# A change to a kernel

A Trainium2 kernel in Tile. Each change is traced through the code before it is run; then its result is given, and at the end why.

## The inputs

From the reference program:

~~~python
D_MODEL = 1024
BATCH = 1
SEQ = 1024
DEPTH = 2
CHUNK = 128
MLSTM_HEADS = 4
MLSTM_INNER = D_MODEL // 2
MLSTM_V = MLSTM_INNER // MLSTM_HEADS
MLSTM_QK = MLSTM_V // 2
RET_HEADS = 4
RET_INNER = D_MODEL // 2
RET_V = RET_INNER // RET_HEADS
RET_QK = RET_V // 2
ROPE_BASE = 10000.0
HYB_INNER = MLSTM_INNER + RET_INNER
HYB_SIZES = (MLSTM_HEADS * MLSTM_QK, MLSTM_HEADS * MLSTM_QK, MLSTM_INNER, MLSTM_HEADS, MLSTM_HEADS, MLSTM_INNER,
             RET_HEADS * RET_QK, RET_HEADS * RET_QK, RET_INNER, RET_INNER)
HYB_PROJ = sum(HYB_SIZES)
HYB_SPLITS = tuple(sum(HYB_SIZES[:i + 1]) for i in range(len(HYB_SIZES) - 1))
SSD_INNER = 2 * D_MODEL
SSD_HEADDIM = 64
SSD_HEADS = SSD_INNER // SSD_HEADDIM
SSD_GROUPS = 8
SSD_STATE = 128
SSD_CONV = 4
SSD_CONV_DIM = SSD_INNER + 2 * SSD_GROUPS * SSD_STATE
SSD_PROJ = SSD_INNER + SSD_CONV_DIM + SSD_HEADS
D_FF = 4 * D_MODEL
kernel_name = "hybrid_mlstm_retention_ssd_trunk"
F32 = jnp.float32
def setup_inputs(seed: int = 0) -> dict:
    key = jax.random.key(seed)
    ks = jax.random.split(key, 20)
    n_even = (DEPTH + 1) // 2
    n_odd = DEPTH // 2
    nrm = jax.random.normal
    dt = jnp.exp(jax.random.uniform(ks[11], (n_odd, SSD_HEADS)) * (math.log(0.1) - math.log(0.001)) + math.log(0.001))
    dt = jnp.maximum(dt, 1e-4)
    return {
        "x": nrm(ks[0], (BATCH, SEQ, D_MODEL), F32),
        "norm_mix_w": 1.0 + 0.02 * nrm(ks[1], (DEPTH, D_MODEL), F32),
        "norm_mlp_w": 1.0 + 0.02 * nrm(ks[2], (DEPTH, D_MODEL), F32),
        "hyb_w_in": nrm(ks[3], (n_even, D_MODEL, HYB_PROJ), F32) * D_MODEL ** -0.5,
        "mlstm_i_bias": 0.1 * nrm(ks[4], (n_even, MLSTM_HEADS), F32),
        "mlstm_f_bias": jnp.linspace(3.0, 6.0, MLSTM_HEADS, dtype=F32)[None, :] + 0.1 * nrm(ks[5], (n_even, MLSTM_HEADS), F32),
        "mlstm_norm_w": 1.0 + 0.02 * nrm(ks[6], (n_even, MLSTM_INNER), F32),
        "ret_norm_w": 1.0 + 0.02 * nrm(ks[7], (n_even, RET_INNER), F32),
        "hyb_w_out": nrm(ks[8], (n_even, HYB_INNER, D_MODEL), F32) * HYB_INNER ** -0.5,
        "ssd_w_in": nrm(ks[9], (n_odd, D_MODEL, SSD_PROJ), F32) * D_MODEL ** -0.5,
        "ssd_conv_w": nrm(ks[10], (n_odd, SSD_CONV, SSD_CONV_DIM), F32) * SSD_CONV ** -0.5,
        "ssd_conv_b": 0.02 * nrm(ks[12], (n_odd, SSD_CONV_DIM), F32),
        "ssd_dt_bias": dt + jnp.log(-jnp.expm1(-dt)),
        "ssd_a_log": jnp.log(jax.random.uniform(ks[13], (n_odd, SSD_HEADS), F32, 1.0, 16.0)),
        "ssd_d": 1.0 + 0.1 * nrm(ks[14], (n_odd, SSD_HEADS), F32),
        "ssd_norm_w": 1.0 + 0.02 * nrm(ks[15], (n_odd, SSD_INNER), F32),
        "ssd_w_out": nrm(ks[16], (n_odd, SSD_INNER, D_MODEL), F32) * SSD_INNER ** -0.5,
        "mlp_w1": nrm(ks[17], (DEPTH, D_MODEL, D_FF), F32) * D_MODEL ** -0.5,
        "mlp_w2": nrm(ks[18], (DEPTH, D_FF, D_MODEL), F32) * D_FF ** -0.5,
        "final_norm_w": 1.0 + 0.02 * nrm(ks[19], (D_MODEL,), F32),
    }
def setup_inputs(seed=0):
    import zlib
    import numpy as np
    out = dict(_drawn_inputs(seed))
    spreads = {}
    factors = {'mlstm_i_bias': 64.0,
     'mlstm_norm_w': 57.563,
     'ret_norm_w': 51.854,
     'ssd_conv_b': 3.848,
     'ssd_norm_w': 94.681,
     'final_norm_w': 23.293,
     'norm_mlp_w': 5.041}
    for name, (base, spread) in spreads.items():
        noise = np.random.default_rng([zlib.crc32(name.encode()), seed]).standard_normal(out[name].shape)
        drawn = base * np.exp(spread * noise) if base else spread * noise
        out[name] = __import__('jax').numpy.asarray(drawn.astype(out[name].dtype))
    for name, factor in factors.items():
        out[name] = (out[name] * factor).astype(out[name].dtype)
    return out
~~~

## The kernel

This version passes the check below. Parts that the changes do not touch are left out, as marked.

~~~python
import math
from contextlib import ExitStack
import concourse.bass as bass
import concourse.tile as tile
from concourse import mybir
from concourse.masks import make_identity
F32 = mybir.dt.float32
F32R = mybir.dt.float32r
AF = mybir.ActivationFunctionType
ALU = mybir.AluOpType
P = 128
T = 1024
D = 1024
FF = 4096
NCH = T // P
HALF = 512
CPH = HALF // P
NEG = -1.0e30
class Trunk:
    def __init__(self, ctx, tc):
        self.tc = tc
        self.nc = tc.nc
# ... lines 23 to 30 stand in the diff
        nc = self.nc
        self.h = self.per.tile([P, NCH, D], F32, name="h")
        self.uh = self.per.tile([P, 8, T], F32R, name="uh")
        self.ul = self.per.tile([P, 8, T], F32R, name="ul")
        self.ident = self.per.tile([P, P], F32, name="ident")
# ... lines 36 to 64 stand in the diff
        s = slice(half * HALF, (half + 1) * HALF)
        for k in range(8):
            for i, (a, u) in enumerate(((hi, self.uh), (hi, self.ul), (lo, self.uh))):
                self.nc.tensor.matmul(
                    ps, a[:, k], u[:, k, s], start=(k == 0 and i == 0), stop=(k == 7 and i == 2)
                )
        return ps
    def hid_tiles(self, pool):
        return [
            [
                pool.tile([P, HALF], F32R, name=f"hid{x}{kk}", tag=f"hid{x}{kk}")
                for kk in range(2)
            ]
            for x in range(2)
        ]
    def proj_out(self, hid, ws, c, evac):
        hh, hl = hid
        s = slice((c % CPH) * P, (c % CPH + 1) * P)
        for hf in range(2):
            n = slice(hf * HALF, (hf + 1) * HALF)
            ps = self.mm.tile([P, HALF], F32, name="mmps", tag="mm")
            for kk in range(2):
                hi, lo = ws[kk]
                for i, (a, w) in enumerate(((hh[kk], hi), (hh[kk], lo), (hl[kk], hi))):
                    self.nc.tensor.matmul(
                        ps, a[:, s], w[:, n], start=(kk == 0 and i == 0), stop=(kk == 1 and i == 2)
                    )
            evac(ps, c, n)
    def add_to_h(self, ps, c, n):
        self.nc.vector.tensor_add(self.h[:, c, n], self.h[:, c, n], ps)
    def rsqrt(self, x, n, scale, eps, tag):
        nc = self.nc
        v = self.sm.tile([P, n], F32, name="v" + tag, tag="v" + tag)
        nc.vector.tensor_scalar(v, x, scale, eps, op0=ALU.mult, op1=ALU.add)
        r = self.sm.tile([P, n], F32, name="r" + tag, tag="r" + tag)
        nc.gpsimd.tensor_tensor(r, v, self.mhalf[:, :n], op=ALU.pow)
        return r
    def load_norm_w(self, w):
        wb = self.per.tile([P, D], F32, name="wb", tag="wb")
        self.nc.sync.dma_start(wb, w.partition_broadcast(P))
        return wb
    def norm_chunk(self, pool, c, wb):
        nc = self.nc
        un = pool.tile([P, D], F32, name="un", tag="un")
        ss = self.sm.tile([P, 1], F32, name="ss", tag="ss")
        nc.scalar.activation(un, self.h[:, c], AF.Square, accum_out=ss)
        r = self.rsqrt(ss, 1, 1.0 / D, 1e-6, "n")
        nc.vector.scalar_tensor_tensor(un, self.h[:, c], r, wb, op0=ALU.mult, op1=ALU.mult)
        return un
    def norm_to_u(self, w):
        nc = self.nc
        wb = self.load_norm_w(w)
        with self.tc.tile_pool(name="norm", bufs=3) as pool:
            for c in range(NCH):
                un = self.norm_chunk(pool, c, wb)
                for q in range(2):
                    pt = self.sc.tile([P, 4, P], F32, name="scps", tag="sc")
                    for j in range(4):
                        k = q * 4 + j
                        nc.tensor.transpose(pt[:, j], un[:, k * P : (k + 1) * P], self.ident)
                    s = (slice(None), slice(q * 4, q * 4 + 4), slice(c * P, (c + 1) * P))
                    nc.scalar.copy(self.uh[s], pt)
# ... lines 127 to 139 stand in the diff
                        nc.scalar.activation(r, ps, AF.Relu)
                        q = tmp.tile([P, HALF], F32, name="sq", tag="sq")
                        nc.vector.tensor_mul(q, r, r)
# ... lines 143 to 151 stand in the diff
        nc.vector.scalar_tensor_tensor(d, x, -1.0, x, op0=ALU.mult, op1=ALU.max)
        nc.scalar.activation(e, d, AF.Exp, scale=-1.0)
        nc.vector.tensor_scalar_add(d, e, 2.0)
        nc.vector.reciprocal(d, d)
        nc.vector.tensor_mul(s, e, d)
        nc.vector.tensor_mul(s2, s, s)
        nc.vector.tensor_scalar_mul(p, s2, 1.0 / 15.0)
# ... lines 159 to 171 stand in the diff
            perm = C[:, 128:256]
            decay = C[:, 256:768].rearrange("p (h t) -> p h t", h=4)
            wq = C[:, 768:1024].rearrange("p (x t) -> p x t", x=2)
            wk_ret = C[:, 1024:1028]
            cdec = C[:, 1028:1030]
            nwr = one.tile([8, P], F32, name="hnwr")
            nc.sync.dma_start(nwr[0:4], m_norm_w.rearrange("(h p) -> h p", p=P))
            nc.sync.dma_start(nwr[4:8], r_norm_w.rearrange("(h p) -> h p", p=P))
            tp = self.sc.tile([P, HALF], F32, name="scps", tag="sc")
            nc.tensor.transpose(tp[:, 0:8], nwr, self.ident[0:8, 0:8])
            nw = one.tile([P, 8], F32, name="hnw")
# ... lines 183 to 202 stand in the diff
                            nc.scalar.copy(raw_t, ps)
                            pp = self.sc.tile([P, HALF], F32, name="scps", tag="sc")
                            nc.tensor.matmul(pp, perm, raw_t, start=True, stop=True)
                            nc.vector.tensor_mul(t, pp, rp[:, 1, s])
                            nc.vector.tensor_mul(raw_t, raw_t, rp[:, 0, s])
# ... lines 208 to 232 stand in the diff
                        nc.sync.dma_start(
                            nm[:, j], nmu_d[pair * 2 + j].partition_broadcast(P)
                        )
                    for j in range(2):
                        x = nm[:, j].rearrange("p (c t) -> p c t", t=P)
                        nc.vector.tensor_add(
                            x, x, mneg.unsqueeze(1).broadcast_to([P, NCH, P])
# ... lines 240 to 247 stand in the diff
                            nc.sync.dma_start(
                                scb[j * 64 : (j + 1) * 64],
                                sc_d[pair * 2 + j, half * HALF : (half + 1) * HALF].partition_broadcast(64),
                            )
                    for cc in range(CPH):
                        c = half * CPH + cc
                        s = slice(cc * P, (cc + 1) * P)
                        tr = self.sc.tile([P, 4, P], F32, name="scps", tag="sc")
                        for j, src in enumerate((kT, v0, v1)):
                            nc.tensor.transpose(tr[:, j], src[half][:, s], self.ident)
                        va = two.tile([P, 2, P + 1], F32, name="va", tag="va")
                        nc.scalar.copy(va[:, :, 0:P], tr[:, 1:3])
                        if ml:
                            nc.gpsimd.memset(va[:, :, P : P + 1], 1.0)
                        kw = two.tile([P, 2, 64], F32, name="kw", tag="kw")
                        if ml:
                            wkc = nat[:, 1, pair * 2 : pair * 2 + 2, c : c + 1]
                        else:
                            wkc = wk_ret[:, p2 * 2 : p2 * 2 + 2].unsqueeze(2)
# ... lines 267 to 271 left out
                        bank = [
                            self.sc.tile([P, HALF], F32, name="scps", tag="sc") for _ in range(2)
                        ]
                        for j in range(2):
                            r = slice(j * 64, (j + 1) * 64)
                            nc.tensor.matmul(
                                bank[j][:, 0:P], kT[half][r, s], qT[half][r, s], start=True, stop=True
                            )
                        pt = two.tile([P, 2, P], F32, name="pt", tag="pt")
                        for j in range(2):
                            if ml:
                                hd = pair * 2 + j
                                nc.scalar.activation(
# ... lines 285 to 287 left out
                                    bias=nat[:, 0, hd, c : c + 1],
                                )
                                nc.vector.tensor_mul(pt[:, j], pt[:, j], bank[j][:, 0:P])
                            else:
                                nc.vector.tensor_mul(
                                    pt[:, j], decay[:, p2 * 2 + j], bank[j][:, 0:P]
                                )
                        if c > 0:
                            qs = two.tile([P, P], F32, name="qs", tag="qs")
                            nc.vector.tensor_mul(
                                qs,
                                qT[half][:, s],
                                scb[:, s] if ml else wq[:, p2],
                            )
                        for j in range(2):
# ... lines 303 to 311 left out
                            nc.scalar.copy(num[:, cc, j, 0:W], av)
                        if c < NCH - 1:
                            dc = self.sc.tile([P, HALF], F32, name="scps", tag="sc")
# ... lines 315 to 319 left out
                            new = two.tile([P, P + 1], F32, name="state", tag="state")
                            if c == 0:
                                nc.vector.tensor_copy(new[:, 0:W], dc[:, 0:W])
                            else:
                                nc.vector.scalar_tensor_tensor(
                                    new[:, 0:W],
                                    state[:, 0:W],
                                    scb[:, cc * P + P - 1 : cc * P + P] if ml else cdec[:, p2 : p2 + 1],
                                    dc[:, 0:W],
                                    op0=ALU.mult,
                                    op1=ALU.add,
# ... lines 331 to 344 stand in the diff
                        else:
                            nc.vector.scalar_tensor_tensor(
                                gt, gt, nw[:, hd : hd + 1], ht, op0=ALU.mult, op1=ALU.mult
                            )
                        nc.scalar.copy(hid[0][j], gt)
# ... lines 350 to 381 stand in the diff
                )
                for h in range(4):
                    o = h * 8 + half * 4
# ... lines 385 to 391 stand in the diff
        nc.vector.scalar_tensor_tensor(fg, p, -2.0, fg, op0=ALU.mult, op1=ALU.add)
        nc.vector.tensor_tensor_scan(b, ones, fg, 0.0, op0=ALU.mult, op1=ALU.add)
        nc.vector.tensor_sub(e, ig, b)
        nc.vector.tensor_tensor_scan(mx, e, e, -3.0e38, op0=ALU.max, op1=ALU.max)
        last = one.tile([32, 2], F32, name="glast")
        nc.vector.tensor_copy(last[:, 0:1], b[:, P - 1 : P])
        nc.vector.tensor_copy(last[:, 1:2], mx[:, P - 1 : P])
        lastr = one.tile([4, 8, 2], F32, name="glastr")
        for h in range(4):
            nc.sync.dma_start(lastr[h : h + 1], last[h * 8 : (h + 1) * 8])
        mrow = one.tile([4, 9], F32, name="gmrow")
        nc.vector.memset(mrow[:, 0:1], 0.0)
        nc.vector.tensor_tensor_scan(
            mrow[:, 1:9], lastr[:, :, 1], lastr[:, :, 0], 0.0, op0=ALU.max, op1=ALU.add
        )
        mprev = one.tile([32, 1], F32, name="gmprev")
# ... lines 408 to 415 left out
        nc.scalar.activation(en, b, AF.Exp, scale=-1.0)
        nmu_d = tc.dram_tile([4, T], F32, name="nmu_d")
        sc_d = tc.dram_tile([4, T], F32, name="sc_d")
        for dst, src in ((nmu_d, nmu), (sc_d, scl)):
            nc.sync.dma_start(dst.rearrange("h (c t) -> (h c) t", t=P), src)
        nat = one.tile([P, 3, 4, NCH], F32, name="gnat")
        tp = self.sc.tile([P, 3, 32], F32, name="scps", tag="sc", padded_shape=[P, 16, 32])
        for j, src in enumerate((e, wk, en)):
            nc.tensor.transpose(tp[:, j], src, self.ident[0:32, 0:32])
        nc.vector.tensor_copy(nat.rearrange("p j h c -> p j (h c)"), tp)
        return nat, sc_d, nmu_d
    def headnorm(self, pool, num, nat, pair, half, ml):
        nc = self.nc
        st = pool.tile([P, CPH, 2, 6], F32, name="bst", tag="bst")
        mv = pool.tile([P, CPH, 2, 2], F32, name="bmv", tag="bmv")
        for cc in range(CPH):
            for j in range(2):
                nc.vector.bn_stats(st[:, cc, j], num[:, cc, j, 0:P])
                nc.vector.bn_aggr(mv[:, cc, j], st[:, cc, j])
        sc = pool.tile([P, CPH, 2], F32, name="hsc", tag="hsc")
        pw = self.mhalf[:, 0:8].rearrange("p (c h) -> p c h", c=CPH)
        if ml:
            r = pool.tile([P, CPH, 2], F32, name="hr", tag="hr")
            en = nat[:, 2, pair * 2 : pair * 2 + 2, half * CPH : (half + 1) * CPH]
            nc.vector.scalar_tensor_tensor(
                r, num[:, :, :, P], -1.0, en.rearrange("p h c -> p c h"), op0=ALU.mult, op1=ALU.max
            )
            nc.vector.tensor_max(r, r, num[:, :, :, P])
# ... lines 444 to 452 left out
        for cc in range(CPH):
            for j in range(2):
                nc.vector.tensor_scalar(
                    num[:, cc, j, 0:P],
                    num[:, cc, j, 0:P],
                    mv[:, cc, j, 0:1],
                    sc[:, cc, j : j + 1],
                    op0=ALU.subtract,
                    op1=ALU.mult,
                )
    def ssd(self, w_in, conv_w, conv_b, dt_bias, a_log, d_skip, norm_w, w_out, mask):
        nc, tc = self.nc, self.tc
# ... lines 465 to 477 stand in the diff
            nc.sync.dma_start(taps[:, 3 * P : 3 * P + 32], d_skip.partition_broadcast(P))
            tp = self.sc.tile([P, HALF], F32, name="scps", tag="sc")
            nc.tensor.transpose(tp[:, 0:P], taps[:, 0:P], self.ident)
            nc.tensor.transpose(tp[:, P : P + 32], taps[0:32, P : 2 * P], self.ident[0:32, 0:32])
            nc.tensor.transpose(
                tp[:, P + 32 : P + 48], taps[0:16, 2 * P : 3 * P], self.ident[0:16, 0:16]
            )
            nc.vector.tensor_scalar_mul(cw.rearrange("p k j -> p (k j)"), tp[:, 0 : P + 32], 0.5)
            nw = one.tile([P, 16], F32, name="snw")
            nc.vector.tensor_copy(nw, tp[:, P + 32 : P + 48])
            dsk = one.tile([P, 16], F32, name="dsk")
            for j in range(2):
                r = slice(j * 64, (j + 1) * 64)
                nc.vector.tensor_copy(
                    dsk[r], taps[r, 3 * P : 3 * P + 32].rearrange("p (t j) -> p t j", j=2)[:, :, j]
# ... lines 493 to 511 stand in the diff
                        else:
                            nc.gpsimd.tensor_copy(xr[:, 0:3], prev[:, HALF : HALF + 3])
                        nc.scalar.copy(xr[:, 3 : 3 + HALF], ps)
                        nc.scalar.activation(
                            t, ps, AF.Identity, scale=cw[:, 3, jt : jt + 1], bias=cw[:, 4, jt : jt + 1]
                        )
                        for k in range(3):
                            nc.vector.scalar_tensor_tensor(
                                t, xr[:, k : k + HALF], cw[:, k, jt : jt + 1], t, op0=ALU.mult, op1=ALU.add
                            )
                        th = two.tile([P, HALF], F32, name="th", tag="th", bufs=1)
                        nc.scalar.activation(th, t, AF.Tanh)
                        nc.vector.scalar_tensor_tensor(t, th, 1.0, t, op0=ALU.add, op1=ALU.mult)
# ... lines 525 to 542 stand in the diff
                for half in range(2):
                    o = half * HALF
                    eh = two.tile([P, 2, HALF], F32, name="eh", tag="eh", bufs=1)
                    for tl in range(2):
                        for j in range(2):
                            nc.sync.dma_start(
                                eh[j * 64 : (j + 1) * 64, tl],
                                ecs_d[g * 4 + tl * 2 + j, o : o + HALF].partition_broadcast(64),
                            )
                    cbp = self.sc.tile([P, CPH, P], F32, name="scps", tag="sc")
                    for cc in range(CPH):
                        s = slice(cc * P, (cc + 1) * P)
                        nc.tensor.matmul(
                            cbp[:, cc], bT[half][:, s], cT[half][:, s], start=True, stop=True
                        )
                    cb = two.tile([P, CPH, P], F32, name="cb", tag="cb", bufs=1)
                    nc.scalar.copy(cb, cbp)
                    y = (x0[half], x1[half])
                    for cc in range(CPH):
                        c = half * CPH + cc
                        s = slice(cc * P, (cc + 1) * P)
                        par, q = c % 2, c // 2
                        cb4 = two.tile([P, 4, P], F32, name="cb4", tag="cb4", bufs=3)
# ... lines 566 to 569 left out
                        for h in range(4):
                            nc.scalar.activation(
                                cb4[:, h], cb4[:, h], AF.Exp, bias=nat[:, 2, par, g * 4 + h, q : q + 1]
                            )
                        nc.vector.tensor_mul(
                            cb4, cb4, cb[:, cc].unsqueeze(1).broadcast_to([P, 4, P])
                        )
                        tr = self.sc.tile([P, 4, P], F32, name="scps", tag="sc")
                        for j, src in enumerate((x0, x1, bT)):
                            nc.tensor.transpose(tr[:, j], src[half][:, s], self.ident)
                        xn = tr[:, 0:2].rearrange("p a (h d) -> p (a h) d", h=2)
                        xd = two.tile([P, 4, 64], F32, name="xd", tag="xd")
                        nc.vector.tensor_mul(
                            xd, xn, nat[:, 0, par, hs, q : q + 1].broadcast_to([P, 4, 64])
# ... lines 584 to 590 left out
                        if c > 0:
                            for tl in range(2):
                                nc.tensor.matmul(
                                    yp[:, 2 + tl],
                                    state[:, tl * P : (tl + 1) * P],
                                    cT[half][:, s],
# ... lines 597 to 599 left out
                        if c < NCH - 1:
                            xw = two.tile([P, 4, 64], F32, name="xw", tag="xw")
                            nc.vector.tensor_mul(
                                xw, xn, nat[:, 1, par, hs, q : q + 1].broadcast_to([P, 4, 64])
                            )
                            bn = two.tile([P, P], F32, name="bn", tag="bn")
                            nc.scalar.copy(bn, tr[:, 2])
                            ds_ = self.sc.tile([P, HALF], F32, name="scps", tag="sc")
# ... lines 608 to 610 left out
                            new = two.tile([P, 256], F32, name="sst", tag="sst")
                            if c == 0:
                                nc.scalar.copy(new, ds_[:, 0:256])
# ... lines 614 to 622 left out
                        for tl in range(2):
                            nc.vector.scalar_tensor_tensor(
# ... lines 625 to 628 left out
                                op0=ALU.mult,
                                op1=ALU.add,
                            )
                            if c > 0:
# ... lines 633 to 660 stand in the diff
                            self.h[:, c, n],
                            ps,
                            r[:, c % CPH : c % CPH + 1],
                            self.h[:, c, n],
                            op0=ALU.mult,
                            op1=ALU.add,
                        )
                    for cc in range(CPH):
# ... lines 669 to 694 stand in the diff
        nc.sync.dma_start(x, d0.rearrange("h (q t) -> (h q) t", q=4))
        a = one.tile([P, 1], F32, name="da")
        al = one.tile([32, 5], F32, name="dal")
        nc.sync.dma_start(al[:, 4:5], a_log.unsqueeze(1))
        nc.vector.tensor_copy(al[:, 0:4], al[:, 4:5].broadcast_to([32, 4]))
        ad = tc.dram_tile([32, 4], F32, name="a_d")
# ... lines 701 to 707 stand in the diff
        nc.vector.scalar_tensor_tensor(dt, p, 2.0, x, op0=ALU.mult, op1=ALU.add)
        nc.vector.tensor_scalar(x, dt, a, -1.0, op0=ALU.mult, op1=ALU.mult)
        for j in range(2):
            s = slice(j * P, (j + 1) * P)
            nc.vector.tensor_tensor_scan(cs[:, s], one_t[:, s], x[:, s], 0.0, op0=ALU.mult, op1=ALU.add)
            nc.scalar.activation(
                te[:, s], cs[:, s], AF.Exp, scale=-1.0, bias=cs[:, (j + 1) * P - 1 : (j + 1) * P]
# ... lines 715 to 720 left out
        for dst, src in ((cs_d, cs), (ecs_d, ecs)):
            nc.sync.dma_start(dst.rearrange("h (q t) -> (h q) t", q=4), src)
        dec = one.tile([P, 32, NCH], F32, name="dec")
        dl = one.tile([P, 2], F32, name="dlast")
        nc.vector.tensor_copy(dl, ecs.rearrange("p (j t) -> p j t", j=2)[:, :, P - 1])
        dec_d = tc.dram_tile([32, NCH], F32, name="dec_d")
        nc.sync.dma_start(dec_d.rearrange("h (q j) -> (h q) j", q=4), dl)
        nc.sync.dma_start(dec, dec_d.partition_broadcast(P))
        nat = one.tile([P, 3, 2, 32, 4], F32, name="dnat")
        for j, src in enumerate((dt, te, ncs)):
            tp = self.sc.tile([P, 4, P], F32, name="scps", tag="sc")
            for par in range(2):
                nc.tensor.transpose(tp[:, par], src[:, par * P : (par + 1) * P], self.ident)
            nc.vector.tensor_copy(nat[:, j].rearrange("p a h q -> p a (h q)"), tp[:, 0:2])
        return nat, cs_d, ecs_d, dec
def trunk(ctx, tc, a, out, upto=99):
    k = Trunk(ctx, tc)
    nc = k.nc
    for c in range(NCH):
# ... lines 740 to 745 left out
    if upto > 1:
        k.norm_to_u(a["norm_mlp_w"][0])
        k.mlp(a["mlp_w1"][0], a["mlp_w2"][0])
# ... lines 749 to 753 left out
        )
    if upto > 3:
        k.norm_to_u(a["norm_mlp_w"][1])
        k.mlp(a["mlp_w1"][1], a["mlp_w2"][1])
    if upto > 4:
        wb = k.load_norm_w(a["final_norm_w"])
    fin = ctx.enter_context(tc.tile_pool(name="fin", bufs=3))
    for c in range(NCH):
        y = k.norm_chunk(fin, c, wb) if upto > 4 else k.h[:, c]
        nc.sync.dma_start(out[0, c * P : (c + 1) * P, :], y)
def shape_constants():
    import numpy as np
# ... lines 766 to 790 left out
_INS = [
    "x", "norm_mix_w", "norm_mlp_w", "hyb_w_in", "mlstm_i_bias", "mlstm_f_bias", "mlstm_norm_w",
    "ret_norm_w", "hyb_w_out", "ssd_w_in", "ssd_conv_w", "ssd_conv_b", "ssd_dt_bias", "ssd_a_log",
    "ssd_d", "ssd_norm_w", "ssd_w_out", "mlp_w1", "mlp_w2", "final_norm_w",
]
def kernel(**inputs):
# ... lines 797 to 803 left out
    for name, v in given.items():
        v = _np.ascontiguousarray(v)
        arrays[f"in_{name}_dram"] = v
        aps[name] = nc.dram_tensor(
            f"in_{name}_dram", v.shape, mybir.dt.from_np(v.dtype), kind="ExternalInput"
# ... lines 809 to 815 left out
~~~

## The check

Each version is built for the chip and then run in the instruction-level simulator with its race detector on. The run must end, and the outputs must be finite and agree with the reference within bounds. A version can fail by a data race, a semaphore race, a deadlock, NaN or inf, wrong values, a read of memory that it has not written, or a refusal by the build. The simulator fills memory that was never written with NaN and refuses most reads of bytes that still belong to an earlier tile. Tile gives a tile its slot at its first write; tiles of one tag take their slots in the order in which the code first writes them, while other ready work may be reordered; a deadlock over slots is found when the kernel is built. The race detector takes semaphore waits and drains, with what follows from them, as order. Queue order serves between TensorE's matmuls and transposes, except in the row-tile case below; on another engine it does not order a compute instruction's write after an earlier compute instruction's read, whatever the distance. It also counts as data races, when nothing orders them, two engines on one PSUM bank and 32-partition quadrant, reads included; two matmuls from different row tiles of one tiling mode into one bank and quadrant; and two Pool instructions in which different Q7 cores both read or both write the same 16 partitions, the cores being counted from each operand's start partition. A wait on an engine's compute instruction covers its earlier compute instructions. Most reads of SBUF or PSUM bytes last written under another tensor's name are refused, padding included.

## Change 1, to the kernel above

~~~diff
--- before.py
+++ after.py
@@ -23,8 +23,7 @@
         def pool(name, bufs, **kw):
             return ctx.enter_context(tc.tile_pool(name=name, bufs=bufs, **kw))
         self.per = pool("per", 1)
-        self.wraw = pool("wraw", 2)
-        self.wsp = pool("wsp", 4)
+        self.wsp = pool("wsp", 1)
         self.sm = pool("sm", 4)
         self.mm = pool("mm", 4, space=bass.MemoryType.PSUM)
         self.sc = pool("sc", 4, space=bass.MemoryType.PSUM)
@@ -36,29 +35,43 @@
         make_identity(nc, self.ident)
         self.mhalf = self.per.tile([P, 16], F32, name="mhalf")
         nc.vector.memset(self.mhalf, -0.5)
-    def load_in(self, w, cols):
-        raw = self.wraw.tile([P, 8, 256], F32, name="raw", tag="raw")
-        o = 0
-        for c0, n in cols:
-            self.nc.sync.dma_start(
-                raw[:, :, o : o + n], w[:, c0 : c0 + n].rearrange("(k p) m -> p k m", p=P)
+    def load_in(self, w, c0):
+        lo = self.wsp.tile([P, 8, P], F32, name="inlo", tag="inlo", bufs=3)
+        src = w[:, c0 : c0 + P].rearrange("(k p) m -> p k m", p=P)
+        self.nc.sync.dma_start(lo, src)
+        return lo
+    def split_in(self, lo):
+        hi = self.wsp.tile([P, 8, P], F32R, name="inhi", tag="inhi", bufs=2)
+        return self.split(hi, lo)
+    def load_out(self, w, r0, pool=None):
+        ws = []
+        for kk in range(2):
+            lo = (pool or self.wsp).tile([P, D], F32, name=f"outlo{kk}", tag=f"outlo{kk}", bufs=1)
+            self.nc.sync.dma_start(lo, w[r0 + kk * P : r0 + (kk + 1) * P, :])
+            ws.append(lo)
+        return ws
+    def split_out(self, ws, pool=None):
+        return [
+            self.split(
+                (pool or self.wsp).tile([P, D], F32R, name=f"outhi{kk}", tag=f"outhi{kk}", bufs=1), lo
             )
-            o += n
-        return raw
-    def load_out(self, w, r0):
-        raw = self.wraw.tile([P, 2, 1024], F32, name="raw", tag="raw")
-        self.nc.sync.dma_start(raw, w[r0 : r0 + 256, :].rearrange("(k p) m -> p k m", p=P))
-        return raw
-    def split(self, src, shape):
-        hi = self.wsp.tile([P] + shape, F32R, name="whi", tag="whi")
-        lo = self.wsp.tile([P] + shape, F32R, name="wlo", tag="wlo")
-        self.nc.scalar.copy(hi, src)
-        self.nc.vector.tensor_sub(lo, src, hi.bitcast(F32))
+            for kk, lo in enumerate(ws)
+        ]
+    def split(self, hi, lo):
+        self.nc.scalar.copy(hi, lo)
+        self.nc.vector.tensor_sub(lo.bitcast(F32R), lo, hi.bitcast(F32))
+        return hi, lo.bitcast(F32R)
+    def split_few(self, cols):
+        hi = self.wsp.tile([P, 8, P], F32R, name="inhi", tag="inhi", bufs=2)
+        lo = self.wsp.tile([P, 8, P], F32, name="inlo", tag="inlo", bufs=3)
+        self.nc.vector.memset(hi.bitcast(F32), 0.0)
+        self.nc.vector.memset(lo, 0.0)
+        lo = lo.bitcast(F32R)
+        for src, c in cols:
+            a, b = (t[:, :, c : c + src.shape[2]] for t in (hi, lo))
+            self.nc.scalar.copy(a, src)
+            self.nc.vector.tensor_sub(b, src, a.bitcast(F32))
         return hi, lo
-    def split_in(self, raw, j):
-        return self.split(raw[:, :, j * P : (j + 1) * P], [8, P])
-    def split_out(self, raw):
-        return [self.split(raw[:, kk], [1024]) for kk in range(2)]
     def proj_in(self, w, half):
         hi, lo = w
         ps = self.mm.tile([P, HALF], F32, name="mmps", tag="mm")
@@ -127,13 +140,17 @@
                     nc.vector.tensor_sub(self.ul[s], pt, self.uh[s].bitcast(F32))
     def mlp(self, w1, w2):
         nc = self.nc
-        with self.tc.tile_pool(name="mlp", bufs=2) as tmp:
-            for b in range(FF // 256):
-                raw1 = self.load_in(w1, [(b * 256, 256)])
-                raw2 = self.load_out(w2, b * 256)
-                hid = [self.hid_tiles(tmp) for half in range(2)]
+        nb = FF // 256
+        with ExitStack() as ctx:
+            tmp = ctx.enter_context(self.tc.tile_pool(name="mlp", bufs=2))
+            hp = [ctx.enter_context(self.tc.tile_pool(name=f"mlph{j}", bufs=2)) for j in range(2)]
+            wp = [self.wsp, ctx.enter_context(self.tc.tile_pool(name="mlpw", bufs=1))]
+            def hidden(b):
+                raw1 = [self.load_in(w1, b * 256 + m * P) for m in range(2)]
+                raw2 = self.load_out(w2, b * 256, wp[b % 2])
+                hid = [self.hid_tiles(hp[b % 2]) for half in range(2)]
                 for m in range(2):
-                    w = self.split_in(raw1, m)
+                    w = self.split_in(raw1[m])
                     for half in range(2):
                         ps = self.proj_in(w, half)
                         r = tmp.tile([P, HALF], F32, name="relu", tag="relu")
@@ -143,9 +160,18 @@
                         hi, lo = hid[half][0][m], hid[half][1][m]
                         nc.scalar.activation(hi, r, AF.Square)
                         nc.vector.tensor_sub(lo, q, hi.bitcast(F32))
-                ws = self.split_out(raw2)
-                for c in range(NCH):
-                    self.proj_out(hid[c // CPH], ws, c, self.add_to_h)
+                return hid, self.split_out(raw2, wp[b % 2])
+            def output(blocks, half):
+                for c in range(half * CPH, (half + 1) * CPH):
+                    for hid, ws in blocks:
+                        self.proj_out(hid[half], ws, c, self.add_to_h)
+            for b in range(nb - 2):
+                blk = hidden(b)
+                for half in range(2):
+                    output([blk], half)
+            blocks = [hidden(b) for b in (nb - 2, nb - 1)]
+            for half in range(2):
+                output(blocks, half)
     def half_softplus_neg_abs(self, t, x):
         nc = self.nc
         e, d, s, s2, p = t(), t(), t(), t(), t()
@@ -159,13 +185,13 @@
         for i in (13, 11, 9, 7, 5, 3):
             nc.vector.scalar_tensor_tensor(p, p, 1.0 / i, s2, op0=ALU.add, op1=ALU.mult)
         nc.vector.scalar_tensor_tensor(p, p, 1.0, s, op0=ALU.add, op1=ALU.mult)
-        return p
+        return p, [e, d, s, s2]
     def hybrid(self, w_in, i_bias, f_bias, m_norm_w, r_norm_w, w_out, consts, rope):
         nc, tc = self.nc, self.tc
         with ExitStack() as ctx:
             one = ctx.enter_context(tc.tile_pool(name="hy1", bufs=1))
             two = ctx.enter_context(tc.tile_pool(name="hy2", bufs=2))
-            act = ctx.enter_context(tc.tile_pool(name="hyact", bufs=18))
+            act = ctx.enter_context(tc.tile_pool(name="hyact", bufs=8))
             C = one.tile([P, consts.shape[1]], F32, name="hyc")
             nc.sync.dma_start(C, consts)
             mneg = C[:, 0:128]
@@ -183,20 +209,23 @@
             nc.vector.tensor_scalar_mul(nw, tp[:, 0:8], 0.5)
             rp = two.tile([P, 2, T], F32, name="rope", tag="wide", bufs=1)
             nc.sync.dma_start(rp, rope)
+            nat = None
             for pair in (2, 3, 0, 1):
                 ml = pair < 2
                 p2 = pair % 2
                 base = (0, 256, 512, 1032) if ml else (1544, 1800, 2056, 2568)
-                raw = self.load_in(w_in, [(base[0] + p2 * P, P), (base[1] + p2 * P, P)])
-                raws = [raw] + [self.load_in(w_in, [(base[x] + p2 * 256, 256)]) for x in (2, 3)]
-                raw_o = self.load_out(w_out, pair * 256)
+                cols = (
+                    [base[x] + p2 * P for x in (0, 1)]
+                    + [base[2] + p2 * 256 + x * P for x in (0, 1)]
+                    + [base[3] + p2 * 256 + x * P for x in (0, 1)]
+                )
                 tiles = []
-                for j in range(6):
-                    w = self.split_in(raws[j // 2], j % 2)
+                for j in range(4):
+                    w = self.split_in(self.load_in(w_in, cols[j]))
                     t2 = []
                     for half in range(2):
                         ps = self.proj_in(w, half)
-                        t = act.tile([P, HALF], F32, name="hact", tag="hact")
+                        t = act.tile([P, HALF], F32, name=f"hact{half}", tag=f"hact{half}")
                         s = slice(half * HALF, (half + 1) * HALF)
                         if j < 2 and not ml:
                             raw_t = two.tile([P, HALF], F32, name="rraw", tag="hrow")
@@ -208,25 +237,11 @@
                             nc.vector.tensor_add(t, t, raw_t)
                         elif j == 0:
                             nc.scalar.mul(t, ps, 0.125)
-                        elif j < 4:
+                        else:
                             nc.scalar.copy(t, ps)
-                        else:
-                            nc.scalar.activation(t, ps, AF.Tanh, scale=0.5)
-                            if ml:
-                                hd = pair * 2 + j - 4
-                                nc.vector.tensor_scalar(
-                                    t, t, 1.0, nw[:, hd : hd + 1], op0=ALU.add, op1=ALU.mult
-                                )
-                            else:
-                                nc.vector.scalar_tensor_tensor(
-                                    t, t, 1.0, ps, op0=ALU.add, op1=ALU.mult
-                                )
                         t2.append(t)
                     tiles.append(t2)
-                ws = self.split_out(raw_o)
-                qT, kT, v0, v1, g0, g1 = tiles
-                if pair == 2:
-                    nat, sc_d, nmu_d = self.gates(one, act, w_in, i_bias, f_bias)
+                qT, kT, v0, v1 = tiles
                 if ml:
                     nm = two.tile([P, 2, T], F32, name="nm", tag="wide", bufs=1)
                     for j in range(2):
@@ -240,8 +255,10 @@
                         )
                 W = P + 1 if ml else P
                 state = None
+                nums = []
                 for half in range(2):
-                    num = two.tile([P, CPH, 2, P + 1], F32, name="num", tag="num", bufs=1)
+                    num = two.tile([P, CPH, 2, P + 1], F32, name="num", tag="num")
+                    nums.append(num)
                     if ml:
                         scb = two.tile([P, HALF], F32, name="scb", tag="hrow")
                         for j in range(2):
@@ -331,14 +348,36 @@
                                 )
                             state = new
                     self.headnorm(two, num, nat, pair, half, ml)
+                if pair == 2:
+                    nat, sc_d, nmu_d = self.gates(one, two, act, w_in, i_bias, f_bias)
+                gs = []
+                for j in range(2):
+                    w = self.split_in(self.load_in(w_in, cols[4 + j]))
+                    t2 = []
+                    for half in range(2):
+                        ps = self.proj_in(w, half)
+                        t = act.tile([P, HALF], F32, name="hgate", tag="hgate", bufs=4)
+                        nc.scalar.activation(t, ps, AF.Tanh, scale=0.5)
+                        if ml:
+                            hd = pair * 2 + j
+                            nc.vector.tensor_scalar(
+                                t, t, 1.0, nw[:, hd : hd + 1], op0=ALU.add, op1=ALU.mult
+                            )
+                        else:
+                            nc.vector.scalar_tensor_tensor(t, t, 1.0, ps, op0=ALU.add, op1=ALU.mult)
+                        t2.append(t)
+                    gs.append(t2)
+                ws = self.split_out(self.load_out(w_out, pair * 256))
+                for half in range(2):
+                    num = nums[half]
                     hid = self.hid_tiles(one)
-                    for j, g in enumerate((g0, g1)):
+                    for j in range(2):
                         ht = self.sc.tile([P, HALF], F32, name="scps", tag="sc")
                         for cc in range(CPH):
                             nc.tensor.transpose(
                                 ht[:, cc * P : (cc + 1) * P], num[:, cc, j, 0:P], self.ident
                             )
-                        gt = g[half]
+                        gt = gs[j][half]
                         hd = 4 + p2 * 2 + j
                         if ml:
                             nc.vector.tensor_mul(gt, gt, ht)
@@ -350,32 +389,24 @@
                         nc.vector.tensor_sub(hid[1][j], gt, hid[0][j].bitcast(F32))
                     for cc in range(CPH):
                         self.proj_out(hid, ws, half * CPH + cc, self.add_to_h)
-    def gates(self, one, act, w_in, i_bias, f_bias):
+    def gates(self, one, two, act, w_in, i_bias, f_bias):
         nc, tc = self.nc, self.tc
-        hi = self.wsp.tile([P, 8, P], F32R, name="whi", tag="whi")
-        lo = self.wsp.tile([P, 8, P], F32R, name="wlo", tag="wlo")
-        nc.vector.memset(hi.bitcast(F32), 0.0)
-        nc.vector.memset(lo.bitcast(F32), 0.0)
         raw = one.tile([P, 8, 8], F32, name="graw")
         nc.sync.dma_start(raw, w_in[:, 1024:1032].rearrange("(k p) m -> p k m", p=P))
-        for x in range(2):
-            a, b = hi[:, :, x * 32 : x * 32 + 4], lo[:, :, x * 32 : x * 32 + 4]
-            r = raw[:, :, x * 4 : x * 4 + 4]
-            nc.scalar.copy(a, r)
-            nc.vector.tensor_sub(b, r, a.bitcast(F32))
+        w = self.split_few([(raw[:, :, 0:4], 0), (raw[:, :, 4:8], 32)])
         bias = one.tile([64, 1], F32, name="gbias")
         nc.sync.dma_start(bias[0:4], i_bias.unsqueeze(1))
         nc.sync.dma_start(bias[32:36], f_bias.unsqueeze(1))
         free = []
         def t():
             if not free:
-                pack = act.tile([P, HALF], F32, name="hact", tag="hact")
-                free.extend(pack[0:32, j * P : (j + 1) * P] for j in range(4))
+                pack = two.tile([P, CPH, 2, P + 1], F32, name="num", tag="num")
+                free.extend(pack[0:32, j // 2, j % 2, 0:P] for j in range(8))
             return free.pop(0)
         ig, fg = t(), t()
         for half in range(2):
-            ps = self.proj_in((hi, lo), half)
-            rows = act.tile([P, HALF], F32, name="hact", tag="hact")
+            ps = self.proj_in(w, half)
+            rows = act.tile([P, HALF], F32, name="hgate", tag="hgate", bufs=4)
             for x, dst in ((0, ig), (32, fg)):
                 nc.scalar.activation(
                     rows[x : x + 4], ps[x : x + 4], AF.Identity, bias=bias[x : x + 4]
@@ -385,7 +416,8 @@
                     nc.sync.dma_start(
                         dst[o : o + 4], rows[x + h : x + h + 1].rearrange("o (c t) -> o c t", t=P)
                     )
-        p = self.half_softplus_neg_abs(t, fg)
+        p, spare = self.half_softplus_neg_abs(t, fg)
+        free.extend(spare)
         b, e, mx, mu, ones = t(), t(), t(), t(), t()
         nc.vector.memset(ones, 1.0)
         nc.vector.tensor_scalar_min(fg, fg, 0.0)
@@ -465,13 +497,13 @@
         with ExitStack() as ctx:
             one = ctx.enter_context(tc.tile_pool(name="ss1", bufs=1))
             two = ctx.enter_context(tc.tile_pool(name="ss2", bufs=2))
-            act = ctx.enter_context(tc.tile_pool(name="ssact", bufs=16))
+            act = ctx.enter_context(tc.tile_pool(name="ssact", bufs=8))
             mneg = one.tile([P, P], F32, name="mneg")
             nc.sync.dma_start(mneg, mask)
             ones = one.tile([P, 1], F32, name="ones1")
             nc.vector.memset(ones, 1.0)
             cw = one.tile([P, 5, 32], F32, name="cw")
-            taps = act.tile([P, HALF], F32, name="sact", tag="sact")
+            taps = act.tile([P, HALF], F32, name="sz", tag="sz", bufs=4)
             nc.sync.dma_start(taps[:, 0:P], conv_w.rearrange("k (j p) -> (k j) p", p=P))
             nc.sync.dma_start(taps[0:32, P : 2 * P], conv_b.rearrange("(j p) -> j p", p=P))
             nc.sync.dma_start(taps[0:16, 2 * P : 3 * P], norm_w.rearrange("(j p) -> j p", p=P))
@@ -493,19 +525,15 @@
                 )
             nat, cs_d, ecs_d, dec = self.ssd_dt(one, act, w_in, dt_bias, a_log)
             for g in range(8):
-                raw_x = self.load_in(w_in, [(2048 + g * 256, 256)])
-                raw_bc = self.load_in(w_in, [(4096 + g * P, P), (5120 + g * P, P)])
-                raw_z = self.load_in(w_in, [(g * 256, 256)])
-                raw_o = self.load_out(w_out, g * 256)
                 conv = []
                 for j in range(4):
-                    w = self.split_in((raw_x, raw_bc)[j // 2], j % 2)
                     jt = (g * 2, g * 2 + 1, 16 + g, 24 + g)[j]
+                    w = self.split_in(self.load_in(w_in, 2048 + jt * P))
                     outs = []
                     prev = None
                     for half in range(2):
                         ps = self.proj_in(w, half)
-                        t = act.tile([P, HALF], F32, name="sact", tag="sact")
+                        t = act.tile([P, HALF], F32, name=f"sact{half}", tag=f"sact{half}")
                         xr = two.tile([P, HALF + 3], F32, name="xr", tag="xr", bufs=3)
                         if half == 0:
                             nc.gpsimd.memset(xr[:, 0:3], 0.0)
@@ -525,18 +553,6 @@
                         outs.append(t)
                         prev = xr
                     conv.append(outs)
-                zs = []
-                for j in range(2):
-                    w = self.split_in(raw_z, j)
-                    outs = []
-                    for half in range(2):
-                        ps = self.proj_in(w, half)
-                        t = act.tile([P, HALF], F32, name="sact", tag="sact")
-                        nc.scalar.activation(t, ps, AF.Tanh, scale=0.5)
-                        nc.vector.scalar_tensor_tensor(t, t, 1.0, ps, op0=ALU.add, op1=ALU.mult)
-                        outs.append(t)
-                    zs.append(outs)
-                ws = self.split_out(raw_o)
                 x0, x1, bT, cT = conv
                 hs = slice(g * 4, g * 4 + 4)
                 state = None
@@ -633,28 +649,36 @@
                                 nc.vector.tensor_add(y[tl][:, s], y[tl][:, s], eh[:, tl, s])
                         if c < NCH - 1:
                             state = new
+                zs = []
+                for j in range(2):
+                    w = self.split_in(self.load_in(w_in, g * 256 + j * P))
+                    outs = []
+                    for half in range(2):
+                        ps = self.proj_in(w, half)
+                        t = act.tile([P, HALF], F32, name="sz", tag="sz", bufs=4)
+                        nc.scalar.activation(t, ps, AF.Tanh, scale=0.5)
+                        nc.vector.scalar_tensor_tensor(t, t, 1.0, ps, op0=ALU.add, op1=ALU.mult)
+                        outs.append(t)
+                    zs.append(outs)
+                ws = self.split_out(self.load_out(w_out, g * 256))
+                for half in range(2):
                     hid = self.hid_tiles(one)
-                    sq = [None, None]
+                    y = (x0[half], x1[half])
                     for j in range(2):
                         zt = zs[j][half]
                         nc.vector.tensor_mul(zt, zt, y[j])
-                        sq[j] = y[j]
-                        nc.scalar.activation(sq[j], zt, AF.Square)
+                        nc.scalar.activation(y[j], zt, AF.Square)
                         w1 = nw[:, g * 2 + j : g * 2 + j + 1]
                         nc.scalar.mul(hid[0][j], zt, w1)
                         nc.vector.scalar_tensor_tensor(
                             hid[1][j], zt, w1, hid[0][j].bitcast(F32), op0=ALU.mult, op1=ALU.subtract
                         )
+                    nc.gpsimd.tensor_add(y[0], y[0], y[1])
                     sp = self.sc.tile([P, HALF], F32, name="scps", tag="sc")
                     for cc in range(CPH):
-                        for j in range(2):
-                            nc.tensor.matmul(
-                                sp[:, cc : cc + 1],
-                                sq[j][:, cc * P : (cc + 1) * P],
-                                ones,
-                                start=(j == 0),
-                                stop=(j == 1),
-                            )
+                        nc.tensor.matmul(
+                            sp[:, cc : cc + 1], y[0][:, cc * P : (cc + 1) * P], ones, start=True, stop=True
+                        )
                     r = self.rsqrt(sp[:, 0:CPH], CPH, 1.0 / 256.0, 4e-5, "y")
                     def evac(ps, c, n, r=r):
                         nc.vector.scalar_tensor_tensor(
@@ -669,26 +693,23 @@
                         self.proj_out(hid, ws, half * CPH + cc, evac)
     def ssd_dt(self, one, act, w_in, dt_bias, a_log):
         nc, tc = self.nc, self.tc
-        free = []
+        free, packs = [], []
         def t():
             if not free:
-                pack = act.tile([P, HALF], F32, name="sact", tag="sact")
+                tag = f"sact{len(packs) % 2}"
+                pack = act.tile([P, HALF], F32, name=tag, tag=tag)
+                packs.append(pack)
                 free.extend(pack[:, j * 256 : (j + 1) * 256] for j in range(2))
             return free.pop(0)
         raw = t().rearrange("p (k m) -> p k m", k=8)
         nc.sync.dma_start(raw, w_in[:, 6144:6176].rearrange("(k p) m -> p k m", p=P))
-        hi = self.wsp.tile([P, 8, P], F32R, name="whi", tag="whi")
-        lo = self.wsp.tile([P, 8, P], F32R, name="wlo", tag="wlo")
-        nc.vector.memset(hi.bitcast(F32), 0.0)
-        nc.vector.memset(lo.bitcast(F32), 0.0)
-        nc.scalar.copy(hi[:, :, 0:32], raw)
-        nc.vector.tensor_sub(lo[:, :, 0:32], raw, hi[:, :, 0:32].bitcast(F32))
+        w = self.split_few([(raw, 0)])
         bias = one.tile([32, 1], F32, name="dbias")
         nc.sync.dma_start(bias, dt_bias.unsqueeze(1))
         d0 = tc.dram_tile([32, T], F32, name="dt_d")
         for half in range(2):
-            ps = self.proj_in((hi, lo), half)
-            rows = act.tile([P, HALF], F32, name="sact", tag="sact")
+            ps = self.proj_in(w, half)
+            rows = act.tile([P, HALF], F32, name="sz", tag="sz", bufs=4)
             nc.scalar.activation(rows[0:32], ps[0:32], AF.Identity, bias=bias)
             nc.sync.dma_start(d0[:, half * HALF : (half + 1) * HALF], rows[0:32])
         x = t()
@@ -701,7 +722,8 @@
         nc.sync.dma_start(ad, al[:, 0:4])
         nc.sync.dma_start(a, ad.rearrange("h (q o) -> (h q) o", o=1))
         nc.scalar.activation(a, a, AF.Exp)
-        p = self.half_softplus_neg_abs(t, x)
+        p, spare = self.half_softplus_neg_abs(t, x)
+        free.extend(spare)
         dt, cs, te, ecs, one_t, ncs = t(), t(), t(), t(), t(), t()
         nc.vector.memset(one_t, 1.0)
         nc.vector.tensor_scalar_max(x, x, 0.0)
~~~

### Trace

**Step 1. Hunks in order.**
- Pools: `wraw` goes and `wsp` defaults to one buffer. New tags are `inlo` (3), `inhi` (2), `outlo0/1` (1) and `outhi0/1` (1).
- Loading and splitting: `load_in` fetches 128 columns, and `split` writes the low part in place. `split_few` zero-fills and places a few columns.
- `mlp`: hidden tiles come from `hp[b % 2]` and output weights from `wp[b % 2]`. The last two blocks are joined.
- `half_softplus_neg_abs` returns its four spare tiles.
- `hybrid`: `hact` becomes `hact0`/`hact1` at 8 each, and gates go to `hgate` (4). `num` loses `bufs=1`, so it has 2 slots. Both nums are kept in `nums`; `gates` moves behind the chunk loop, and gating with `proj_out` runs in a second half loop.
- `gates`: scratch comes from tag `num`, `rows` from tag `hgate`.
- `ssd`: `sact0/1` and `sz` replace `sact`. The z projection and gating move behind the chunks. The squares are summed on Pool and then meet one matmul per chunk.
- `ssd_dt`: packs alternate between `sact0` and `sact1`, and spares are reused.

**Step 2. Splitting in place.** `self.nc.scalar.copy(hi, lo)` reads `lo`. Then `tensor_sub(lo.bitcast(F32R), lo, hi.bitcast(F32))` overwrites it element by element from the same addresses. Does the write race the ScalarE read? The subtraction also reads `hi`, which the copy writes, so it waits for the copy. The output coincides exactly with the first input rather than being shifted, and two tensor inputs exclude the 2-port mode. The data are sound.

**Step 3. `split_few`.** With columns (0, 4) and (32, 4), both tiles are fully zeroed before the slices are written. `src.shape[2]` is 4 for the gates and 32 for dt. The `proj_in` matmul reads all 128 columns, all of them written under their own names.

**Step 4. Space.** The shared part before was `wraw` 16 KiB plus `wsp` 32 KiB, 48 in all. It is now 12 + 8 + 8 + 8 = 36 KiB. In hybrid, activations go from 36 KiB to 16 + 16 + 8 = 40, and `num` gains 4128 bytes. The net is about 4 KiB below the passing code. In ssd, activations go from 32 to 40 against the 12 saved, again about 4 KiB less. The new mlp pools hold two sets of 16 KiB hidden tiles, 16 KiB of weights and 8 KiB of temporaries. That is 72 KiB, less than hybrid's pools. No growth in the peak appears.

**Step 5. `mlp` slots.** At b=0, `outlo` and `outhi` come from `wsp`, and the four hid tags take one slot per half of two. At b=1 everything comes from the other set. At b=13, set 1 is reused after b=11's output, which is earlier in code. For 14 and 15, sets 0 and 1 are both live, and the joined output reads each. No tile in `hidden(15)` needs a slot held by block 14: `inlo` and `inhi` are released by `proj_in`, `relu` and `sq` by their own readers. The mm slots are evacuated one after another. This closes.

**Step 6. `hybrid`, pair 2, up to the chunks.** `nat = None` at the start, and pair 2 has `ml` false. `headnorm` reads `nat` only under `if ml`, as do the printed chunk uses of `scb` and `nat`. Lines 267 to 271 and 285 to 287 are left out and are not guessed at. `hact0` and `hact1` use four slots of eight each, so two pairs fit.

The loop `for half in range(2)` takes `num = two.tile(..., tag="num")` each time. The pool is `hy2` with `bufs=2`. Half 0 takes slot 0 and half 1 takes slot 1, and both are written by the evacuation copies into `num[:, cc, j, 0:W]`. Both slots are now owned.

**Step 7. Who still reads these two tiles?** `headnorm` does, and so does the later loop: `num = nums[half]`, then `nc.tensor.transpose(ht[:, cc * P : ...], num[:, cc, j, 0:P], self.ident)`. That loop stands after the call to `gates`, so neither num can be released before those transposes.

**Step 8. What does `gates` ask for?** `if pair == 2: ... self.gates(one, two, act, ...)` comes first. Its `t()` does `pack = two.tile([P, CPH, 2, P + 1], F32, name="num", tag="num")`. This is the third tile of a two-slot tag, so its first write waits for slot 0, that is, for the half 0 transposes of step 7. A pack holds eight pieces. `ig`, `fg` and the five softplus pieces use seven; one left plus four spares cover `b, e, mx, mu, ones`. The first pack alone is enough for the question.

**Step 9. Can the half 0 transposes run ahead of `gates`?** Their inputs, `num` and `ident`, are ready, and other ready work may be reordered. But they are the first writes of `ht`, tag `sc`. In code order an `sc` tile stands before it inside `gates`: `tp = self.sc.tile([P, 3, 32], ..., tag="sc", ...)`, first written by `nc.tensor.transpose(tp[:, j], src, ...)` for `src` in `(e, wk, en)`. Tiles of one tag are first written in code order, so `ht` must follow `tp`. The first source `e` comes from `tensor_sub(e, ig, b)`, and `e` and `ig` both lie in the pack.

The circle is: pack waits for release of half 0's `num`; that waits for the transposes into `ht`; `ht` waits its turn behind `tp`; `tp` waits for `e` in the pack. Four `sc` buffers do not help, since the order within the tag holds, not the count.

**Step 10. A second circle in the same place.** The `rows` tiles take two of four `hgate` slots, and their DMAs write into `ig` and `fg`, hence into the blocked pack. Gate tiles 1 and 2 take the other two slots; gate tile 3 needs a `rows` slot and cannot get it. `hid[0][1]` for half 0 needs `gs[1][0]`, which is that third tile. This is independent confirmation that nothing moves on.

**Step 11. `ssd`, briefly.** `ssd_dt` runs before the group loop. Raw, x and five softplus pieces use seven of four packs' eight; one left plus four spares give five of the six further tiles, so a fifth pack is taken. That is three `sact0` and two `sact1` of eight. `sz` carries taps, two `rows`, then four per group, and their readers do not wait on later `sz` tiles. `nc.gpsimd.tensor_add(y[0], y[0], y[1])` has SBUF operands only and follows both Squares by data. The single matmul with `ones` gives the same sum over 256 values. No fault is seen.

**Step 12. Weighing.** Splits, space, mlp and ssd close. The slot cycle in pair 2 does not depend on timing, since two live nums and the order of tag `sc` fix it on every schedule. It is met while the kernel is built, before any value or race could be examined. The forecast is a deadlock over the `num` slots.

Verdict before the run: it deadlocks (chance of passing: 4 in 100).

### Result

The version deadlocked.

~~~text
DeadlockException: Deadlock detected!
Tile outlo0_1923 (needed by I-1924, InstDMACopy from kernel.py::50) is waiting for a slot of tag 'outlo0' (without tag= or offset=, a tile's tag is its name) of pool 'wsp' (bufs=1); all of that tag's slots are held by outlo0_1088.
Tile outlo1_1925 (needed by I-1926, InstDMACopy from kernel.py::50) is waiting for a slot of tag 'outlo1' (without tag= or offset=, a tile's tag is its name) of pool 'wsp' (bufs=1); all of that tag's slots are held by outlo1_1090.
Tile wb_8502 (needed by I-8503, InstDMACopy from kernel.py::117) is waiting for a slot of tag 'wb' (without tag= or offset=, a tile's tag is its name) of pool 'per' (bufs=1); all of that tag's slots are held by wb_3824.
Tile num_838 (needed by I-866, InstDMACopy from kernel.py::416) is waiting for a slot of tag 'num' (without tag= or offset=, a tile's tag is its name) of pool 'hy2' (bufs=2); all of that tag's slots are held by num_550, num_688.
Tile hgate_1057 (needed by I-1058, InstActivation from kernel.py::360) is waiting for a slot of tag 'hgate' (without tag= or offset=, a tile's tag is its name) of pool 'hyact' (bufs=4); all of that tag's slots are held by hgate_1024, hgate_864, hgate_900, hgate_996.
Tile inlo_1467 (needed by I-1468, InstDMACopy from kernel.py::41) is waiting for a slot of tag 'inlo' (without tag= or offset=, a tile's tag is its name) of pool 'wsp' (bufs=3); all of that tag's slots are held by inlo_1266, inlo_1337, inlo_1408.
Tile inhi_1410 (needed by I-1411, InstTensorCopy from kernel.py::61) is waiting for a slot of tag 'inhi' (without tag= or offset=, a tile's tag is its name) of pool 'wsp' (bufs=2); all of that tag's slots are held by inhi_1268, inhi_1339.
If the tiles on a line above must be live at the same time, raise bufs= for their tag or give some of them another tag.
  line 833, in kernel: with tile.TileContext(nc) as tc:
~~~

## Trying a fix

Steps 6 to 10 found it: num_838 is the pack of `gates`, and num_550 and num_688 are pair 2's two nums; hgate_1057 is step 10's third gate tile. A repair must run `gates` before either num is taken; moving the call costs no SBUF.

~~~diff
--- before.py
+++ after.py
@@ -243,4 +243,6 @@
                     tiles.append(t2)
                 qT, kT, v0, v1 = tiles
+                if pair == 2:
+                    nat, sc_d, nmu_d = self.gates(one, two, act, w_in, i_bias, f_bias)
                 if ml:
                     nm = two.tile([P, 2, T], F32, name="nm", tag="wide", bufs=1)
@@ -349,6 +351,4 @@
                             state = new
                     self.headnorm(two, num, nat, pair, half, ml)
-                if pair == 2:
-                    nat, sc_d, nmu_d = self.gates(one, two, act, w_in, i_bias, f_bias)
                 gs = []
                 for j in range(2):
~~~

The packs now take `num` slots before pair 2's nums, and all their readers stand inside `gates`. Twelve pieces outlast one pack; the left-out lines likely take four more, so two packs fill two slots. Three packs live together would deadlock, which is unlikely. The two `rows` tiles are released by their DMAs before the four gate tiles. Pool sizes stay the same. The in-place F32R splits, not reached before, remain the main risk. Chance of passing: 87 in 100.

The patched version was refused by the build.

~~~text
DOES NOT COMPILE: [INTERNAL_ERROR] [NCC_INLA001] Unhandled exception with message: === BIR verification failed ===
Reason: Instruction output is consumed by FP32r matmult I-298 but is not rounded to FP32r
Instruction: I-291
Opcode: DMACopy
Instruction Source: (DMACopy: I-291)Source Kernel "kernel:"File "kernel.py",line 41
Output index: 0
Argument AP:
Access Pattern: [[1024,128],[128,8],[1,128]]
Offset: 0
Memory Location: {inlo_290}@SB<0,104128>(128x4096)#Internal DebugInfo: <inlo_290||[128, 8, 128]>
[cut]
~~~

### A second try, on top of the first

The slot circle is gone: the build reached the compiler's verifier, which refused a fault hidden behind it. I-291 is the DMA of `load_in` into inlo_290, an F32 write; `split` then writes the low part into the same tile through `lo.bitcast(F32R)`, and matmul I-298 reads it. The later rounded write does not clear the DMA's. The in-place `split` set this off, and `outlo0/1` share the slip. A DMA that rounds would lose the low bits, so raw data need a tile that no FP32r matmul reads. Input and output raws are both 4 KiB, so one `raw` buffer serves both. With two `inhi`, two `inlo` and four output tiles, that makes nine tiles, the same 36 KiB; each of the two mlp sets keeps 16 KiB.

~~~diff
--- before.py
+++ after.py
@@ -37,35 +37,37 @@
         nc.vector.memset(self.mhalf, -0.5)
     def load_in(self, w, c0):
-        lo = self.wsp.tile([P, 8, P], F32, name="inlo", tag="inlo", bufs=3)
+        raw = self.wsp.tile([P, 8, P], F32, name="raw", tag="raw")
         src = w[:, c0 : c0 + P].rearrange("(k p) m -> p k m", p=P)
-        self.nc.sync.dma_start(lo, src)
-        return lo
-    def split_in(self, lo):
+        self.nc.sync.dma_start(raw, src)
+        return raw
+    def split_in(self, raw):
         hi = self.wsp.tile([P, 8, P], F32R, name="inhi", tag="inhi", bufs=2)
-        return self.split(hi, lo)
-    def load_out(self, w, r0, pool=None):
+        lo = self.wsp.tile([P, 8, P], F32R, name="inlo", tag="inlo", bufs=2)
+        return self.split(hi, lo, raw)
+    def load_out(self, w, r0):
         ws = []
         for kk in range(2):
-            lo = (pool or self.wsp).tile([P, D], F32, name=f"outlo{kk}", tag=f"outlo{kk}", bufs=1)
-            self.nc.sync.dma_start(lo, w[r0 + kk * P : r0 + (kk + 1) * P, :])
-            ws.append(lo)
+            raw = self.wsp.tile([P, D], F32, name="raw", tag="raw")
+            self.nc.sync.dma_start(raw, w[r0 + kk * P : r0 + (kk + 1) * P, :])
+            ws.append(raw)
         return ws
     def split_out(self, ws, pool=None):
         return [
             self.split(
-                (pool or self.wsp).tile([P, D], F32R, name=f"outhi{kk}", tag=f"outhi{kk}", bufs=1), lo
+                (pool or self.wsp).tile([P, D], F32R, name=f"outhi{kk}", tag=f"outhi{kk}", bufs=1),
+                (pool or self.wsp).tile([P, D], F32R, name=f"outlo{kk}", tag=f"outlo{kk}", bufs=1),
+                raw,
             )
-            for kk, lo in enumerate(ws)
+            for kk, raw in enumerate(ws)
         ]
-    def split(self, hi, lo):
-        self.nc.scalar.copy(hi, lo)
-        self.nc.vector.tensor_sub(lo.bitcast(F32R), lo, hi.bitcast(F32))
-        return hi, lo.bitcast(F32R)
+    def split(self, hi, lo, raw):
+        self.nc.scalar.copy(hi, raw)
+        self.nc.vector.tensor_sub(lo, raw, hi.bitcast(F32))
+        return hi, lo
     def split_few(self, cols):
         hi = self.wsp.tile([P, 8, P], F32R, name="inhi", tag="inhi", bufs=2)
-        lo = self.wsp.tile([P, 8, P], F32, name="inlo", tag="inlo", bufs=3)
+        lo = self.wsp.tile([P, 8, P], F32R, name="inlo", tag="inlo", bufs=2)
         self.nc.vector.memset(hi.bitcast(F32), 0.0)
-        self.nc.vector.memset(lo, 0.0)
-        lo = lo.bitcast(F32R)
+        self.nc.vector.memset(lo.bitcast(F32), 0.0)
         for src, c in cols:
             a, b = (t[:, :, c : c + src.shape[2]] for t in (hi, lo))
@@ -148,5 +150,5 @@
             def hidden(b):
                 raw1 = [self.load_in(w1, b * 256 + m * P) for m in range(2)]
-                raw2 = self.load_out(w2, b * 256, wp[b % 2])
+                raw2 = self.load_out(w2, b * 256)
                 hid = [self.hid_tiles(hp[b % 2]) for half in range(2)]
                 for m in range(2):
~~~

Each tile that an FP32r matmul reads is now written by an F32R copy or subtraction, or by the zero memset form that the passing kernel used. The single `raw` slot is released by its own split, which needs only tiles freed by earlier matmuls, so no circle forms even where `mlp` loads four before splitting. Space in `wsp` stays at 36 KiB. A data race or an error of values, unreachable so far, is the remaining risk. Chance of passing: 86 in 100.

The patched version passed the check.

The pass confirms that with the call before the nums and with raw data in their own tile the kernel builds, races nothing and gives right values; it was not run on a chip. The patch cures both faults. It gives up the in-place split, the three `inlo` load buffers and the place of `gates` behind the chunk loop. No run tested the new split at the old place of the call.

Try 1 says that a repair "must run `gates` before either num is taken". The call could also stand after the nums' readers, or the scratch could have its own tag, if the space allows. "Twelve pieces outlast one pack" is false: they are twelve requests, four of them met by spares, so one pack's eight pieces serve. That more pieces follow is a guess at left-out lines. Try 2 names only "an F32R copy or subtraction, or by the zero memset form"; hidden tiles are also written by a Square activation and by `nc.scalar.mul`.

## Why change 1 failed

By the check's rules a third tile of a two-slot tag waits for a release, and tiles of one tag are first written in code order, so the nums' last readers stay behind the `sc` tile `tp` inside `gates`. The message names no `sc` tile; that link follows from the printed code and the check's rule on the order within a tag. Before the change the scratch came from tag `hact` with 18 buffers, apart from `num`, and the call stood before the first num was taken.

The second rule is the compiler's, shown by its refusal: an output consumed by an FP32r matmul has to be rounded to FP32r, and the later rounded write over the same tile did not excuse the earlier plain DMA. The zero memsets through `bitcast(F32)`, in the passing kernel and in the patched one, are accepted. Before the change the raw data lay in `wraw`, and the FP32r matmuls took their weights only from `whi` and `wlo`, both F32R tiles.

On a chip. The build stops while the instructions are being ordered, so no program exists and nothing reaches a chip.

The trace in hindsight. Steps 7 to 9 decided the deadlock: two live nums, a third request, and `ht` behind `tp`. Step 4 is false in "That is 72 KiB": two 16 KiB hidden pools, 16 KiB of weights and 8 KiB of temporaries make 56 KiB. Step 10 is false in "independent confirmation": releasing half 0's num needs only transposes, not `hid[0][1]` or the third gate tile, so the `hgate` wait depends on the first circle.

Step 12 is false in "Splits, space, mlp and ssd close". Step 2 weighed the order and the overlap of the in-place write but not the F32 DMA into a tile that an FP32r matmul reads, and the build refused that once the deadlock was gone. The patched version ran the joined `mlp` blocks and the regrouped `ssd` without a fault, with the splits no longer in place. Steps 6 and 8 name or touch left-out lines, but the cycle needs none of them.

To carry over. When scratch is moved onto a tag whose tiles now stay live across a call, count the live tiles at the call against `bufs`. Then check whether their last readers need a tile of another tag first written after one inside the call. When a buffer is reused in place for an FP32r matmul, check the dtype of every write into it, not only of the last.
